# Modulation columns computed by row dot products from transposed weight units, and the first FFN's lead-in reordered around its fifth gate/up block

A Trainium2 kernel in Tile, reviewed for correctness before it was run.

## The reference

~~~python
import math
import jax
import jax.numpy as jnp
from jax import lax
import numpy as np
D_MODEL = 1024
BATCH = 1
SEQ = 256
DEPTH = 2
HEAD_DIM = 64
A_HEADS = 6
B_HEADS = 5
C_HEADS = 5
MIX_WIDTH = (A_HEADS + B_HEADS + C_HEADS) * HEAD_DIM
DILATED_PATTERNS = ((128, 1), (512, 4), (2048, 16))
MLA_Q_RANK = 256
MLA_KV_RANK = 128
MLA_NOPE_DIM = 64
MLA_ROPE_DIM = 32
MLA_V_DIM = HEAD_DIM
IDX_HEADS = 8
IDX_DIM = 64
IDX_ROPE_DIM = 32
TOPK_MAX = 256
D_FF = 2816
MACARON_WEIGHT = 0.5
N_BUCKETS = 32
MAX_DISTANCE = 128
ROPE_THETA = 10000.0
QBLOCK = 128
RMS_EPS = 1e-6
N_MOD = 9
NEG_INF = -1e30
IN_SPLITS = (A_HEADS * HEAD_DIM, A_HEADS * HEAD_DIM, A_HEADS * HEAD_DIM,
             MLA_Q_RANK, MLA_KV_RANK, MLA_ROPE_DIM,
             C_HEADS * HEAD_DIM, C_HEADS * HEAD_DIM, C_HEADS * HEAD_DIM,
             IDX_HEADS * IDX_DIM, IDX_DIM, IDX_HEADS)
IN_WIDTH = sum(IN_SPLITS)
kernel_name = 'hybrid_dilated_mla_dsa_macaron_adaln'
def rmsnorm(x, g):
    xf = x.astype(jnp.float32)
    y = xf * lax.rsqrt(jnp.mean(xf * xf, axis=-1, keepdims=True) + RMS_EPS)
    return (y * g.astype(jnp.float32)).astype(x.dtype)
def modulate(x, shift, scale):
    return x * (1 + scale[:, None, :]) + shift[:, None, :]
def swiglu(x, w_gu, w_down):
    g, u = jnp.split(x @ w_gu, 2, axis=-1)
    return (jax.nn.silu(g) * u) @ w_down
def t5_bucket(dist):
    n = jnp.maximum(dist, 0)
    max_exact = N_BUCKETS // 2
    nf = jnp.maximum(n, 1).astype(jnp.float32)
    large = max_exact + (jnp.log(nf / max_exact) / math.log(MAX_DISTANCE / max_exact)
                         * (N_BUCKETS - max_exact)).astype(jnp.int32)
    large = jnp.minimum(large, N_BUCKETS - 1)
    return jnp.where(n < max_exact, n, large)
def rope(x, pos):
    half = x.shape[-1] // 2
    inv = ROPE_THETA ** (-jnp.arange(half, dtype=jnp.float32) / half)
    ang = pos.astype(jnp.float32)[..., None] * inv
    cos = jnp.cos(ang)[:, :, None, :]
    sin = jnp.sin(ang)[:, :, None, :]
    x1 = x[..., :half].astype(jnp.float32)
    x2 = x[..., half:].astype(jnp.float32)
    return jnp.concatenate([x1 * cos - x2 * sin, x2 * cos + x1 * sin], axis=-1).astype(x.dtype)
def dilated_branch(q, k, v, window, dilation, bias_tab):
    B, T, H, Dh = q.shape
    n = T // dilation
    steps = window // dilation
    n_pad = -(-n // QBLOCK) * QBLOCK
    nb = n_pad // QBLOCK
    def regroup(z):
        z = z.reshape(B, n, dilation, H, Dh).transpose(0, 2, 1, 3, 4)
        z = jnp.pad(z, ((0, 0), (0, 0), (0, n_pad - n), (0, 0), (0, 0)))
        return z.reshape(B, dilation, nb, QBLOCK, H, Dh)
    def band(z):
        prev = jnp.pad(z, ((0, 0), (0, 0), (1, 0), (0, 0), (0, 0), (0, 0)))[:, :, :-1]
        return jnp.concatenate([prev, z], axis=3)
    qb = regroup(q)
    kband = band(regroup(k))
    vband = band(regroup(v))
    logits = jnp.einsum('bdnqhe,bdnkhe->bdnhqk', qb, kband).astype(jnp.float32) * HEAD_DIM ** -0.5
    qi = jnp.arange(QBLOCK)[:, None]
    kj = jnp.arange(2 * QBLOCK)[None, :]
    step = QBLOCK + qi - kj
    bias = bias_tab[t5_bucket(step * dilation)].astype(jnp.float32).transpose(2, 0, 1)
    in_band = (step >= 0) & (step <= steps)
    key_idx = jnp.arange(nb)[:, None, None] * QBLOCK + kj[None] - QBLOCK
    valid = in_band[None] & (key_idx >= 0)
    logits = jnp.where(valid[None, None, :, None], logits + bias, NEG_INF)
    m = jnp.max(logits, axis=-1, keepdims=True)
    p = jnp.exp(logits - m)
    s = jnp.sum(p, axis=-1, keepdims=True)
    o = jnp.einsum('bdnhqk,bdnkhe->bdnqhe', (p / s).astype(v.dtype), vband)
    lse = (m + jnp.log(s))[..., 0]
    o = o.reshape(B, dilation, n_pad, H, Dh)[:, :, :n].transpose(0, 2, 1, 3, 4).reshape(B, T, H, Dh)
    lse = lse.transpose(0, 1, 2, 4, 3).reshape(B, dilation, n_pad, H)[:, :, :n]
    lse = lse.transpose(0, 2, 1, 3).reshape(B, T, H)
    return o, lse
def dilated_attention(q, k, v, bias_tab):
    results = [dilated_branch(q, k, v, w, d, bias_tab) for (w, d) in DILATED_PATTERNS]
    outs = jnp.stack([r[0] for r in results], axis=0).astype(jnp.float32)
    lses = jnp.stack([r[1] for r in results], axis=0)
    wts = jax.nn.softmax(lses, axis=0)
    return jnp.sum(wts[..., None] * outs, axis=0).astype(q.dtype)
def causal_block_attention(q, k, v, scale):
    B, T, H, _ = q.shape
    kpos = jnp.arange(T)
    def one_block(i):
        start = i * QBLOCK
        q_b = lax.dynamic_slice_in_dim(q, start, QBLOCK, axis=1)
        qpos = start + jnp.arange(QBLOCK)
        logits = jnp.einsum('bqhd,bkhd->bhqk', q_b, k).astype(jnp.float32) * scale
        logits = jnp.where(kpos[None, :] <= qpos[:, None], logits, NEG_INF)
        p = jax.nn.softmax(logits, axis=-1)
        return jnp.einsum('bhqk,bkhd->bqhd', p.astype(v.dtype), v)
    out = lax.map(one_block, jnp.arange(T // QBLOCK))
    return out.transpose(1, 0, 2, 3, 4).reshape(B, T, H, v.shape[-1])
def mla_attention(cq, ckv, k_rope_raw, pos, q_norm, w_uq, kv_norm, w_ukv):
    B, T, _ = cq.shape
    q = (rmsnorm(cq, q_norm) @ w_uq).reshape(B, T, B_HEADS, MLA_NOPE_DIM + MLA_ROPE_DIM)
    q = jnp.concatenate([q[..., :MLA_NOPE_DIM], rope(q[..., MLA_NOPE_DIM:], pos)], axis=-1)
    kv = (rmsnorm(ckv, kv_norm) @ w_ukv).reshape(B, T, B_HEADS, MLA_NOPE_DIM + MLA_V_DIM)
    k_nope = kv[..., :MLA_NOPE_DIM]
    v = kv[..., MLA_NOPE_DIM:]
    k_r = rope(k_rope_raw[:, :, None, :], pos)
    k = jnp.concatenate([k_nope, jnp.broadcast_to(k_r, (B, T, B_HEADS, MLA_ROPE_DIM))], axis=-1)
    return causal_block_attention(q, k, v, (MLA_NOPE_DIM + MLA_ROPE_DIM) ** -0.5)
def dsa_attention(q, k, v, iq, ik, iw, pos, ik_norm, bias_tab):
    B, T, H, Dh = q.shape
    n_sel = min(TOPK_MAX, T // 4)
    iq = iq.reshape(B, T, IDX_HEADS, IDX_DIM)
    iq = jnp.concatenate([rope(iq[..., :IDX_ROPE_DIM], pos), iq[..., IDX_ROPE_DIM:]], axis=-1)
    ik = rmsnorm(ik, ik_norm)[:, :, None, :]
    ik = jnp.concatenate([rope(ik[..., :IDX_ROPE_DIM], pos), ik[..., IDX_ROPE_DIM:]], axis=-1)[:, :, 0]
    iw = iw.astype(jnp.float32) * (IDX_HEADS ** -0.5 * IDX_DIM ** -0.5)
    kpos = jnp.arange(T)
    bidx = jnp.arange(B)[:, None, None]
    def one_block(i):
        start = i * QBLOCK
        qpos = start + jnp.arange(QBLOCK)
        iq_b = lax.dynamic_slice_in_dim(iq, start, QBLOCK, axis=1)
        iw_b = lax.dynamic_slice_in_dim(iw, start, QBLOCK, axis=1)
        rel = jax.nn.relu(jnp.einsum('bqhd,bkd->bqhk', iq_b, ik).astype(jnp.float32))
        score = jnp.einsum('bqhk,bqh->bqk', rel, iw_b)
        score = jnp.where(kpos[None, None, :] <= qpos[None, :, None], score, -jnp.inf)
        _, idx = lax.top_k(score, n_sel)
        dist = qpos[None, :, None] - idx
        kg = k[bidx, idx]
        vg = v[bidx, idx]
        q_b = lax.dynamic_slice_in_dim(q, start, QBLOCK, axis=1)
        logits = jnp.einsum('bqhd,bqkhd->bhqk', q_b, kg).astype(jnp.float32) * Dh ** -0.5
        logits = logits + bias_tab[t5_bucket(dist)].astype(jnp.float32).transpose(0, 3, 1, 2)
        logits = jnp.where((dist >= 0)[:, None], logits, NEG_INF)
        p = jax.nn.softmax(logits, axis=-1)
        return jnp.einsum('bhqk,bqkhd->bqhd', p.astype(v.dtype), vg)
    out = lax.map(one_block, jnp.arange(T // QBLOCK))
    return out.transpose(1, 0, 2, 3, 4).reshape(B, T, H, Dh)
def hybrid_mixer(n, pos, rel_bias, w_in, q_norm, w_uq, kv_norm, w_ukv, ik_norm, w_out):
    B, T, _ = n.shape
    offsets = np.cumsum(IN_SPLITS)[:-1].tolist()
    (qa, ka, va, cq, ckv, kr, qc, kc, vc, iq, ik, iw) = jnp.split(n @ w_in, offsets, axis=-1)
    bias_a = rel_bias[:, :A_HEADS]
    bias_c = rel_bias[:, A_HEADS:]
    oa = dilated_attention(qa.reshape(B, T, A_HEADS, HEAD_DIM), ka.reshape(B, T, A_HEADS, HEAD_DIM),
                           va.reshape(B, T, A_HEADS, HEAD_DIM), bias_a)
    ob = mla_attention(cq, ckv, kr, pos, q_norm, w_uq, kv_norm, w_ukv)
    oc = dsa_attention(qc.reshape(B, T, C_HEADS, HEAD_DIM), kc.reshape(B, T, C_HEADS, HEAD_DIM),
                       vc.reshape(B, T, C_HEADS, HEAD_DIM), iq, ik, iw, pos, ik_norm, bias_c)
    o = jnp.concatenate([oa.reshape(B, T, -1), ob.reshape(B, T, -1), oc.reshape(B, T, -1)], axis=-1)
    return o @ w_out
def setup_inputs(seed: int = 0) -> dict:
    key = jax.random.key(seed)
    ks = iter(jax.random.split(key, 32))
    f32 = jnp.float32
    L, D = DEPTH, D_MODEL
    def dense(shape, fan_in, gain=1.0):
        return gain * fan_in ** -0.5 * jax.random.normal(next(ks), shape, f32)
    def norm_gain(shape):
        return 1.0 + 0.05 * jax.random.normal(next(ks), shape, f32)
    x = jax.random.normal(next(ks), (BATCH, SEQ, D), f32)
    c = jax.random.normal(next(ks), (BATCH, D), f32)
    offset = jax.random.randint(next(ks), (BATCH, 1), 0, 4096, dtype=jnp.int32)
    positions = offset + jnp.arange(SEQ, dtype=jnp.int32)[None, :]
    rel_bias = 0.5 * jax.random.normal(next(ks), (N_BUCKETS, A_HEADS + C_HEADS), f32)
    ada_w = dense((L, D, N_MOD * D), D, 0.5)
    ada_b = 0.02 * jax.random.normal(next(ks), (L, N_MOD * D), f32)
    norm_ffn1 = norm_gain((L, D))
    ffn1_w_gu = dense((L, D, 2 * D_FF), D)
    ffn1_w_down = dense((L, D_FF, D), D_FF)
    norm_mix = norm_gain((L, D))
    w_in = dense((L, D, IN_WIDTH), D)
    mla_q_norm = norm_gain((L, MLA_Q_RANK))
    mla_w_uq = dense((L, MLA_Q_RANK, B_HEADS * (MLA_NOPE_DIM + MLA_ROPE_DIM)), MLA_Q_RANK)
    mla_kv_norm = norm_gain((L, MLA_KV_RANK))
    mla_w_ukv = dense((L, MLA_KV_RANK, B_HEADS * (MLA_NOPE_DIM + MLA_V_DIM)), MLA_KV_RANK)
    idx_k_norm = norm_gain((L, IDX_DIM))
    w_out = dense((L, MIX_WIDTH, D), MIX_WIDTH)
    norm_ffn2 = norm_gain((L, D))
    ffn2_w_gu = dense((L, D, 2 * D_FF), D)
    ffn2_w_down = dense((L, D_FF, D), D_FF)
    final_norm = norm_gain((D,))
    return {'x': x, 'c': c, 'positions': positions, 'rel_bias': rel_bias,
            'ada_w': ada_w, 'ada_b': ada_b,
            'norm_ffn1': norm_ffn1, 'ffn1_w_gu': ffn1_w_gu, 'ffn1_w_down': ffn1_w_down,
            'norm_mix': norm_mix, 'w_in': w_in,
            'mla_q_norm': mla_q_norm, 'mla_w_uq': mla_w_uq,
            'mla_kv_norm': mla_kv_norm, 'mla_w_ukv': mla_w_ukv,
            'idx_k_norm': idx_k_norm, 'w_out': w_out,
            'norm_ffn2': norm_ffn2, 'ffn2_w_gu': ffn2_w_gu, 'ffn2_w_down': ffn2_w_down,
            'final_norm': final_norm}
def reference(x, c, positions, rel_bias, ada_w, ada_b, norm_ffn1, ffn1_w_gu, ffn1_w_down,
              norm_mix, w_in, mla_q_norm, mla_w_uq, mla_kv_norm, mla_w_ukv, idx_k_norm,
              w_out, norm_ffn2, ffn2_w_gu, ffn2_w_down, final_norm):
    h = x
    cond = jax.nn.silu(c)
    for l in range(DEPTH):
        mod = cond @ ada_w[l] + ada_b[l]
        (sh1, sc1, g1, sh2, sc2, g2, sh3, sc3, g3) = jnp.split(mod, N_MOD, axis=-1)
        n1 = modulate(rmsnorm(h, norm_ffn1[l]), sh1, sc1)
        h = h + MACARON_WEIGHT * g1[:, None, :] * swiglu(n1, ffn1_w_gu[l], ffn1_w_down[l])
        n2 = modulate(rmsnorm(h, norm_mix[l]), sh2, sc2)
        h = h + g2[:, None, :] * hybrid_mixer(n2, positions, rel_bias, w_in[l], mla_q_norm[l],
                                              mla_w_uq[l], mla_kv_norm[l], mla_w_ukv[l],
                                              idx_k_norm[l], w_out[l])
        n3 = modulate(rmsnorm(h, norm_ffn2[l]), sh3, sc3)
        h = h + MACARON_WEIGHT * g3[:, None, :] * swiglu(n3, ffn2_w_gu[l], ffn2_w_down[l])
    return rmsnorm(h, final_norm)
_drawn_inputs = setup_inputs
def setup_inputs(seed=0):
    import zlib
    import numpy as np
    out = dict(_drawn_inputs(seed))
    spreads = {}
    factors = {'norm_ffn1': 4.571,
     'norm_mix': 3.616,
     'mla_q_norm': 8.0,
     'mla_kv_norm': 8.0,
     'idx_k_norm': 6.095,
     'norm_ffn2': 5.113}
    for name, (base, spread) in spreads.items():
        noise = np.random.default_rng([zlib.crc32(name.encode()), seed]).standard_normal(out[name].shape)
        drawn = base * np.exp(spread * noise) if base else spread * noise
        out[name] = jnp.asarray(drawn.astype(out[name].dtype))
    for name, factor in factors.items():
        out[name] = (out[name] * factor).astype(out[name].dtype)
    return out
~~~

## The kernel before

This version passed the check below.

Parts that the change does not touch are left out, as marked.

~~~python
from contextlib import ExitStack
import numpy as np
import concourse.bass as bass
import concourse.tile as tile
from concourse import mybir
from concourse._compat import with_exitstack
from concourse.masks import make_identity
F32 = mybir.dt.float32
F32R = mybir.dt.float32r
I32 = mybir.dt.int32
AF = mybir.ActivationFunctionType
ALU = mybir.AluOpType
PSUM = bass.MemoryType.PSUM
DRAM = bass.MemoryType.DRAM
P = 128
DEPTH = 2
D = 1024
KD = D // P
T = 256
NT = T // P
DFF = 2816
NB = DFF // 256
HD = 64
AH, BH, CH = 6, 5, 5
EPS = 1e-6
HP = 400
SKEW = 2
FIRST_WOUT = 5
HOLDS = 'pppv'
PIN_AT = 3
TURN_AT = 3
DIRECT = 2
LAG = 100
PIN_DOWN = 4
PIN_WOUT = 1
LEADB = 4
JOB_PARTS = [7, 11, 10, 9]
FIRST_DOWN = {4: [0, 1], 5: [2], 6: [3, 4], 7: [5], 8: [6, 7], 9: [8, 9], 10: [10]}
STEPS = [['a0', 'M0', 'M1', 'q1', 'q2', 'i0', 'q4', 'q3', 'q0', 'b1', 'i2', 'b3', 'a1', 'b0', 'j0', 'i4', 'b4', 'a2', 'i6', 'v0', 'r0', 'b2', 'r1', 'v1', 'h2', 'c0', 'c1', 'j1', 'c2', 'r2', 'c3', 'h0', 'j2', 'h4', 'r3', 'r4', 'j3', 'V0', 'V1', 'r5', 'c4', 'r6', 'j4', 'r7', 'm0', 'j5', 'p2', 'j6', 'z0', 'C0', 'p0', 'w0', 'p1', 'w2', 'w1', 'j7', 'p3', 'w3', 'C4', 'p4', 'C2', 'w4'], ['M0', 'M1', 'q4', 'q2', 'q0', 'q1', 'a0', 'i0', 'i2', 'q3', 'b1', 'a1', 'b0', 'i4', 'a2', 'b4', 'i6', 'b3', 'v0', 'r0', 'j0', 'v1', 'b2', 'h0', 'r1', 'c0', 'r2', 'c1', 'h2', 'c2', 'j1', 'j2', 'j3', 'r3', 'c3', 'h4', 'j4', 'j5', 'r4', 'r5', 'r6', 'r7', 'c4', 'V0', 'V1', 'm0', 'C2', 'z0', 'p0', 'p1', 'C0', 'j6', 'p2', 'C4', 'w0', 'p3', 'w2', 'j7', 'p4', 'w3', 'w4', 'w1']]
RS = 0
SG = 1
PL = 1
TK = 1
IO = 0
EGA = 1
PTB = 4
EN = 5
CB = 6
HB = 5
SCE = 'SV'
HO = 0
RE = 0
DFS = [[1, 2, 2], [1, 2, 1]]
DWS = [[1, 1, 2], [1, 1, 1]]
TICKS = ['abcvVhC', 'abcvVhCw']
DN = 0
NEB = 3
ADA_PLAN = 'G1.SC2.SH2.SC3.SH3,G2,G3.1SC1.1SH1.1SC2,1SH2.1G1.1SC3.1SH3,1G2,1G3'
NEG = -1e30
TOPK = T // 4
IDXH = 8
QA, KA, VA, CQ, CKV, KR, QC, KC, VC, IQ, IK, IW = (
    0, 384, 768, 1152, 1408, 1536, 1568, 1888, 2208, 2528, 3040, 3104)
IN_W = 3112
G1W = 488
SH1, SC1, G1, SH2, SC2, G2, SH3, SC3, G3 = range(9)
MOD_COLS = (SH1, SC1, SH2, SC2, SH3, SC3)
NCOLS = 8 + DEPTH * 24 + DEPTH * len(MOD_COLS) * KD
ROPE_INV = [1.0, 0.5623413324356079, 0.3162277638912201, 0.17782793939113617,
# ... lines 70 to 72 left out
BUCKET_FIRST = [0, 1, 2, 3, 4, 5, 6, 7, 8, 9, 10, 11, 12, 13, 14, 15,
                16, 19, 21, 24, 27, 31, 35, 40, 46, 52, 59, 67, 77, 87, 99, 113]
def ada_unit(l, v, i):
    return ("kc", "ada_w", l, (2 * i, 2 * i + 2), [(v * D, D)])
def ada_cols(l, v, k, nk):
    return ("adT", v, l, (k, k + nk), None)
def lead_unit(name, l, k):
# ... lines 80 to 132 left out
WO_ORDER = [(0, 1), (2, 3), (4, 5), (6, 7)]
class Stream:
    def __init__(self):
        self.units = []
    def add(self, u):
        self.units.append(u)
def spread(n, parts, i):
    return n * (i + 1) // parts - n * i // parts
@with_exitstack
def trunk(ctx, tc, stream, x, cols, rows, positions, rel_bias, ada_b, final_norm, onehot, addc, inv, crow, out, order):
    nc = tc.nc
    V, S, G, SY = nc.vector, nc.scalar, nc.gpsimd, nc.sync
# ... lines 145 to 154 left out
    cst = ctx.enter_context(tc.tile_pool(name="cst", bufs=1))
    wk = ctx.enter_context(tc.tile_pool(name="wk", bufs=2))
    ps = ctx.enter_context(tc.tile_pool(name="ps", bufs=4, space=PSUM))
    dr = ctx.enter_context(tc.tile_pool(name="dr", bufs=1, space=DRAM))
# ... lines 159 to 163 left out
    def load(u, tag="raw", parts=1):
        n = unit_len(u)
        if tag == "raw":
            t = wk.tile([P, 2048], F32, tag="raw", name=nm("raw"), bufs=3)
# ... lines 168 to 176 left out
    def three(tag, name):
        return wk.tile([P, 384], F32, tag=tag, name=name, bufs=NEB)
    def x4(name, dt=F32):
        return wk.tile([P, D], dt, tag="x4", name=name, bufs=8)
    def split(src, big=False):
# ... lines 182 to 184 left out
        else:
            hi = wk.tile([P, 1024], F32R, tag="hi", name=nm("hi"), bufs=6)
            lo = wk.tile([P, 1024], F32R, tag="lo", name=nm("lo"), bufs=6)
# ... lines 188 to 198 left out
    def after(ins, first):
        tc.add_manual_dep(ins.ins, first.ins.name, mybir.DependencyInfo(
# ... lines 201 to 204 left out
    def psB():
        return ps.tile([P, 512], F32, tag="B", name=nm("pb"))
    def psA():
        return ps.tile([P, 512], F32, tag="A", name=nm("pa"))
    def mm3(o, a, b, asl, bsl, first, last):
        ah, al = a
        bh, bl = b
# ... lines 212 to 214 left out
        return i
    def passes(o, t, w, nT, between=None):
        seq = []
        for k in range(KD + PL):
# ... lines 219 to 222 left out
        for i, (k, x, y) in enumerate(seq):
# ... lines 224 to 226 left out
            m = PE.matmul(o, nT[x][:, k, t * P:(t + 1) * P], ws[y][:, cs], start=(i == 0), stop=(i == len(seq) - 1))
            if between and i == 3 * PIN_AT:
                after(m, last_t[0])
    h = []
    for t in range(NT):
        ht = cst.tile([P, D], F32, name=f"h{t}")
        h.append(ht)
    colt = cst.tile([P, NCOLS], F32, name="colt")
# ... lines 235 to 237 left out
    condb = cst.tile([P, D], F32, name="condb")
    SY.dma_start(condb, bass.AP(tensor=crow.tensor, offset=crow.offset, ap=[[0, P], [1, D]]))
    pos_i = cst.tile([P, NT], I32, name="pos_i")
    SY.dma_start(pos_i, positions)
    invt = cst.tile([P, 16], F32, name="invt")
    SY.dma_start(invt, bass.AP(tensor=inv.tensor, offset=inv.offset, ap=[[0, P], [1, 16]]))
    ident = cst.tile([P, P], F32, name="ident")
    make_identity(nc, ident)
    identr = cst.tile([P, P], F32R, name="identr")
    V.tensor_copy(identr, ident)
    ones_f = three("neg", name="ones_f")[:, 0:P]
    V.memset(ones_f, 1.0)
    onec = cst.tile([P, 1], F32, name="onec")
    V.memset(onec, 1.0)
    ones_r = cst.tile([P, P], F32R, name="ones_r")
    V.tensor_copy(ones_r, ones_f)
    mhalf = cst.tile([P, 4], F32, name="mhalf")
    V.memset(mhalf, -0.5)
    mone = cst.tile([P, 2], F32, name="mone")
    V.memset(mone, -1.0)
    invn = cst.tile([P, 3], F32, name="invn")
    for i, w in enumerate((256, 128, 64)):
        V.memset(invn[:, i:i + 1], 1.0 / w)
    cond = cst.tile([P, KD], F32, name="cond")
    S.activation(cond, colt[:, 0:8], AF.Silu)
    S.activation(condb, condb, AF.Silu)
    leadb = cst.tile([P, KD], F32, name="leadb")
    V.scalar_tensor_tensor(leadb, colt[:, 8 + DEPTH * 24 + KD:8 + DEPTH * 24 + 2 * KD], 1.0, colt[:, 8:8 + KD],
                           op0=ALU.add, op1=ALU.mult)
    def rsqrt(dst, src):
        G.tensor_tensor(dst, src, mhalf[:, :src.shape[1]], op=ALU.pow)
    cosf = cst.tile([P, NT, 32], F32, name="cosf")
    sinf = cst.tile([P, NT, 32], F32, name="sinf")
    def rope_tables():
        pos = cst.tile([P, NT], F32, name="pos")
        V.tensor_copy(pos, pos_i)
        a = cst.tile([P, NT, 16], F32, name="rt_a")
        k, kh, kl = three("pe", name="rt_k")[:, 0:96].rearrange("p (i t j) -> i p t j", i=3, t=NT)
        for t in range(NT):
            V.tensor_scalar(a[:, t], invt, pos[:, t:t + 1], None, op0=ALU.mult)
        magic = 1.5 * 2.0 ** 23
        two_pi = 2.0 * np.pi
# ... lines 280 to 285 left out
        c3 = float(np.float32(two_pi - c1 - c2))
        V.tensor_scalar(k, a, 1.0 / two_pi, None, op0=ALU.mult)
        V.tensor_scalar(k, k, magic, None, op0=ALU.add)
        V.tensor_scalar(k, k, -magic, None, op0=ALU.add)
        V.tensor_scalar(kh, k, 1.0 / 4096.0, None, op0=ALU.mult)
        V.tensor_scalar(kh, kh, magic, None, op0=ALU.add)
        V.tensor_scalar(kh, kh, -magic, None, op0=ALU.add)
        V.tensor_scalar(kh, kh, 4096.0, None, op0=ALU.mult)
        V.tensor_sub(kl, k, kh)
        for m, c in ((kh, c1), (kl, c1), (kh, c2), (kl, c2), (k, c3)):
            V.scalar_tensor_tensor(a, m, -c, a, op0=ALU.mult, op1=ALU.add)
        lim = 3.1415925
        V.tensor_scalar(a, a, lim, -lim, op0=ALU.min, op1=ALU.max)
        V.tensor_scalar(k, a, -1.0, None, op0=ALU.mult)
        V.tensor_tensor(kl, a, k, op=ALU.max)
        V.tensor_scalar(kl, kl, -1.0, float(np.pi / 2), op0=ALU.mult, op1=ALU.add)
        S.activation(sinf[:, :, 16:32], a, AF.Sin)
        S.activation(cosf[:, :, 0:16], kl, AF.Sin)
        V.tensor_copy(cosf[:, :, 16:32], cosf[:, :, 0:16])
        V.tensor_scalar(sinf[:, :, 0:16], sinf[:, :, 16:32], -1.0, None, op0=ALU.mult)
    nbias = AH + CH + 1
    biasm = cst.tile([P, nbias, T], F32, name="biasm")
    bias_state = {}
    def bias_rows():
        rb = cst.tile([32, nbias], F32, name="rb")
        V.memset(rb, 0.0)
        G.dma_start(rb[:, 0:AH + CH], rel_bias)
        oh = x4("oh")
        first_dma = G.dma_start(oh[0:32, 0:512], onehot)
        after(first_dma, prior[1])
        g = x4("gtab")
        after(G.dma_start(g[0:nbias, 512:1024], addc), prior[1])
        bias_state["in"] = rb, oh, g
    def bias_store():
        rb, oh, g = bias_state["in"]
        p = psB()
        PE.matmul(p[0:nbias, :], rb, oh[0:32, 0:512], start=True, stop=True)
        V.tensor_add(g[0:nbias, 0:512], p[0:nbias, :], g[0:nbias, 512:1024])
        scr = dr.tile([nbias, 512], F32, name="scr")
        G.dma_start(scr, g[0:nbias, 0:512])
        src = scr[:, :]
        bias_state["rev"] = []
        for q in range(nbias // 4):
            s = x4(nm("brev"))
            G.dma_start(s.rearrange("p (h j) -> p h j", h=4),
                        bass.AP(tensor=src.tensor, offset=src.offset + q * 4 * 512, ap=[[1, P], [512, 4], [1, T]]))
            bias_state["rev"].append(s)
    def bias_flip():
        for q, s in enumerate(bias_state["rev"]):
            v = s.rearrange("p (h j) -> p h j", h=4)
            V.tensor_copy(biasm[:, 4 * q:4 * q + 4, :], bass.AP(tensor=v.tensor, offset=v[:, :, T - 1:T].offset,
                                                               ap=[v.ap[0], [T, 4], [-1, T]]))
    class Ada:
        def __init__(self, l, v):
            self.l, self.v, self.i = l, v, 0
            self.acc = None
        def step(self):
            l, v, i = self.l, self.v, self.i
            gate = v in (G1, G2, G3)
            if i == 0:
                self.acc = wk.tile([P, D], F32, tag="acc", name=nm("acc"), bufs=1)
                if gate:
                    G.memset(self.acc, 0.0)
                    G.dma_start(self.acc[0:1, :], ada_b[l:l + 1, v * D:(v + 1) * D])
            raw = load(ada_unit(l, v, i))
            for kk in range(2):
                k = 2 * i + kk
                src = raw[:, kk * D:(kk + 1) * D]
                if k == 0 and not gate:
                    iv = V.tensor_scalar(self.acc, src, cond[:, 0:1], None, op0=ALU.mult)
                else:
                    iv = V.scalar_tensor_tensor(self.acc, src, cond[:, k:k + 1], self.acc, op0=ALU.mult, op1=ALU.add)
                if hold:
                    after(iv, hold[1])
            self.i += 1
            if self.i == 4:
                self.finish()
        def finish(self):
            l, v, acc = self.l, self.v, self.acc
            if v in (G1, G2, G3):
                hi, lo = split(acc)
                g = wk.tile([P, D], F32, tag="gate", name=nm("gate"), bufs=1)
                for j in range(2):
                    p = psB()
                    js = slice(j * 512, (j + 1) * 512)
                    PE.matmul(p, ones_r, hi[:, js], start=True, stop=False)
                    PE.matmul(p, ones_r, lo[:, js], start=False, stop=True)
                    S.activation(g[:, js], p, AF.Copy, scale=(1.0 if v == G2 else 0.5))
                mods[l, v] = g
                return
            m = wk.tile([P, KD], F32, tag="modc", name=nm("modc"), bufs=8)
            for j in range(2):
                p = psB()
                for k in range(4):
                    PE.transpose(p[:, k * P:(k + 1) * P], acc[:, (4 * j + k) * P:(4 * j + k + 1) * P], ident)
                V.reduce_sum(m[:, 4 * j:4 * j + 4], p.rearrange("p (k q) -> p k q", k=4), axis=mybir.AxisListType.X)
            b = MOD_COLS.index(v)
            b0 = 8 + DEPTH * 24 + (l * len(MOD_COLS) + b) * KD
            V.tensor_add(m, m, colt[:, b0:b0 + KD])
            if v in (SC1, SC2, SC3):
                s = {SC1: 0, SC2: 1, SC3: 2}[v]
                gc = colt[:, 8 + 24 * l + 8 * s:16 + 24 * l + 8 * s]
                V.scalar_tensor_tensor(m, m, 1.0, gc, op0=ALU.add, op1=ALU.mult)
            mods[l, v] = m
    mods = {}
# ... lines 391 to 401 left out
    def rstd_of(t, z):
        ss = wk.tile([P, 4], F32, tag="ss", name=nm("ss"), bufs=4)
        for j in range(2):
            js = slice(j * 512, (j + 1) * 512)
            S.activation(z[:, js], h[t][:, js], AF.Square, scale=1.0 / 32.0, accum_out=ss[:, j:j + 1])
        if RS == 0:
            V.scalar_tensor_tensor(ss[:, 2:3], ss[:, 0:1], EPS, ss[:, 1:2], op0=ALU.add, op1=ALU.add)
        elif RS == 1:
            G.scalar_tensor_tensor(ss[:, 2:3], ss[:, 0:1], EPS, ss[:, 1:2], op0=ALU.add, op1=ALU.add)
        elif RS == 2:
            G.tensor_scalar(ss[:, 2:3], ss[:, 0:1], EPS, None, op0=ALU.add)
            G.tensor_tensor(ss[:, 2:3], ss[:, 2:3], ss[:, 1:2], op=ALU.add)
        elif RS == 3:
            G.tensor_scalar(ss[:, 2:3], ss[:, 0:1], ss[:, 1:2], EPS, op0=ALU.add, op1=ALU.add)
        rsqrt(ss[:, 3:4], ss[:, 2:3])
        return ss[:, 3:4]
    last_t = [None]
    marks = {}
    def norm_z(t):
        z = wk.tile([P, D], F32, tag="tok", name=nm("z"))
        r = rstd_of(t, z)
        for j in range(2):
            js = slice(j * 512, (j + 1) * 512)
            if j == 0:
                marks['z', t] = V.tensor_scalar(z[:, js], h[t][:, js], r, None, op0=ALU.mult)
            else:
                S.activation(z[:, js], h[t][:, js], AF.Copy, scale=r)
        return z
    def norm_a(t):
        z = norm_z(t)
        pp = [psB() for _ in range(2)]
        if t == 0:
            turn(z, pp)
        return z, pp
    def turn(z, pp, behind=None):
        for k in range(KD):
            last_t[0] = PE.transpose(pp[k % 2][:, k // 2 * P:(k // 2 + 1) * P], z[:, k * P:(k + 1) * P], ident)
            if behind and k < 2:
                after(last_t[0], behind)
    def norm_b(t, nT, z, pp, a, sh):
        ts_ = slice(t * P, (t + 1) * P)
        def act(k, dst):
            return S.activation(dst, pp[k % 2][:, k // 2 * P:(k // 2 + 1) * P], AF.Identity, bias=sh[:, k:k + 1], scale=a[:, k:k + 1])
        def dve(k):
            return V.tensor_scalar(z[:, k * P:(k + 1) * P], pp[k % 2][:, k // 2 * P:(k // 2 + 1) * P], a[:, k:k + 1], sh[:, k:k + 1],
                            op0=ALU.mult, op1=ALU.add)
        for k in range(0, KD, 2):
            zz = z[:, k * P:(k + 2) * P].rearrange("p (c t) -> p c t", c=2)
            hs = nT[0][:, k:k + 2, ts_]
            if k < DIRECT and SG:
                act(k, nT[0][:, k, ts_])
                ia = act(k + 1, nT[0][:, k + 1, ts_])
                for i in (k, k + 1):
                    d = dve(i)
                    if SG == 2 and i:
                        after(d, iv)
                    iv = V.tensor_sub(nT[1][:, i, ts_], z[:, i * P:(i + 1) * P], nT[0][:, i, ts_].bitcast(F32))
                continue
            if k < DIRECT:
                act(k, nT[0][:, k, ts_])
                dve(k + 1)
                ia = act(k + 1, nT[0][:, k + 1, ts_])
                dve(k)
            else:
                act(k, z[:, k * P:(k + 1) * P])
                d = dve(k + 1)
                if SG and k == DIRECT:
                    after(d, iv)
                ia = S.copy(hs, zz)
            iv = V.tensor_sub(nT[1][:, k:k + 2, ts_], zz, hs.bitcast(F32))
        marks['v', t] = iv
        marks['a', t] = ia
        return ia, iv
    def mm_pair(p, w, cs, n2, k, first, last):
        i = PE.matmul(p, w[0][:, cs], n2[:, k], start=first, stop=False)
        PE.matmul(p[:, 0:T], w[1][:, cs], n2[:, k, 0], start=False, stop=last)
        return i
    def pair_tile():
        n2 = wk.tile([P, KD, 2, T], F32R, tag="nT", name=nm("nT"), bufs=1)
        return n2[:, :, 0], n2[:, :, 1], n2
    def norm(l, vsc, vsh):
        nT = pair_tile()
        def front():
            with tc.high_priority(offset=HP):
                norm_b(0, nT, *norm_a(0), mods[l, vsc], mods[l, vsh])
            with tc.high_priority(offset=HP - 60):
                return norm_a(1)
        def back(z, pp, m):
            with tc.high_priority(offset=HP - LAG):
                turn(z, pp, m)
                return norm_b(1, nT, z, pp, mods[l, vsc], mods[l, vsh])
        return nT, (front, back)
    def residual(t, j, acc, g):
        z = wk.tile([P, 512], F32, tag="half", name=nm("rz"), bufs=HB)
        js = slice(j * 512, (j + 1) * 512)
        with tc.high_priority(offset=HP):
            V.tensor_tensor(z, acc[t][j], g[:, js], op=ALU.mult)
            V.tensor_add(h[t][:, js], h[t][:, js], z)
    def rowacc(acc, t, js_, a, w, first, last):
        ts_ = slice(t * P, (t + 1) * P)
        r = []
        for x, y in ((0, 0), (0, 1), (1, 0)):
            for j in js_:
                r.append(PE.matmul(acc[t][j], a[x][:, ts_], w[y][:, j * 512:(j + 1) * 512],
                                   start=first and x + y == 0, stop=last and x == 1))
        return r
    def chunk_tile():
        return (wk.tile([P, T], F32R, tag="chh", name=nm("chh"), bufs=CB),
                wk.tile([P, T], F32R, tag="chl", name=nm("chl"), bufs=CB))
    def ffn(l, wgu, wdn, nT, norm_fns, jobs, gate_v, first=False, tail=None):
        acc = [[None, None], [None, None]]
        gu_units_, dn_units_, act = {}, {}, {}
        def get_gu(b):
            if b not in gu_units_:
                if b and (IO == 2 or IO == 1 and b == 1):
                    r = [load(gu_unit(wgu, l, b, side)) for side in range(2)]
                    w = [split(r[i % 2][:, i // 2 * 1024:(i // 2 + 1) * 1024]) for i in range(4)]
                    gu_units_[b] = (w[0::2], w[1::2])
                else:
                    gu_units_[b] = tuple(split_unit(load(gu_unit(wgu, l, b, side)), 2048) for side in range(2))
            return gu_units_[b]
        def gu_mm(ps2, f, between=None):
            gg, uu = get_gu(f // 2)
            for i, w in enumerate((gg[f % 2], uu[f % 2])):
                for k in range(KD):
                    if between and 8 * i + k == TK:
                        between(m)
                    cs = slice(k * P, (k + 1) * P)
                    if len(ps2) == 2:
                        m = mm_pair(ps2[i], w, cs, nT[2], k, k == 0, k == KD - 1)
                    else:
                        m = mm3(ps2[0][:, i * T:(i + 1) * T], w, (nT[0][:, k], nT[1][:, k]), (slice(None), cs), slice(None),
                                k == 0, k == KD - 1)
        def gu_rows(t, between):
            p = psB()
            ws = [w for side in get_gu(0) for w in side]
            passes(p, t, lambda k: (ws[k // 2], slice((k % 2) * 512, (k % 2 + 1) * 512)), nT, between)
            return row_act(p)
        def row_act(p):
            sil = three("neg", name=nm("sil"))[:, 0:T]
            S.activation(sil, p[:, 0:256], AF.Silu)
            pr = three("pe", name=nm("pr"))[:, 0:T]
            V.tensor_tensor(pr, sil, p[:, 256:512], op=ALU.mult)
            return pr
        def lead():
            m = {}
            for v in (SC1, SH1):
                m[v] = mods[0, v] = wk.tile([P, KD], F32, tag="modc", name=nm("modc"), bufs=8)
            raws = {}
            def fetch(k):
                raws[k] = [load(ada_cols(0, v, k, 1), "x4") for v in (SC1, SH1)] + [load(lead_unit(wgu, l, k))]
            def dot(src, dst, scale, first):
                V.tensor_tensor_reduce(out=src, in0=src, in1=condb, op0=ALU.mult, op1=ALU.add, scale=scale, scalar=first,
                                       accum_out=dst)
            fetch(0)
            zT = [biasm[:, 4 * j:4 * j + 4, :] for j in range(2)]
            for t in range(NT):
                z = norm_z(t)
                for j in range(2):
                    p = psA()
                    for k in range(4):
                        PE.transpose(p[:, k * P:(k + 1) * P], z[:, (4 * j + k) * P:(4 * j + k + 1) * P], ident)
                    pv = p.rearrange("p (k q) -> p k q", k=4)
                    dst = zT[j][:, :, t * P:(t + 1) * P]
                    S.copy(dst, pv) if j else V.tensor_copy(dst, pv)
            banks = None
            ws = {0: split_unit(raws[0][2], 2048)}
            for k in range(KD):
                if k + 1 < KD:
                    fetch(k + 1)
                sc, sh, _ = raws[k]
                col = 8 + DEPTH * 24 + k
                a, b = m[SC1][:, k:k + 1], m[SH1][:, k:k + 1]
                dot(sc, a, colt[:, 8 + k:9 + k], leadb[:, k:k + 1])
                dot(sh, b, 1.0, colt[:, col:col + 1])
                src = zT[k // 4][:, k % 4]
                S.activation(nT[0][:, k], src, AF.Identity, bias=b, scale=a)
                tmp = three("neg", name=nm("zm"))[:, 0:T]
                S.activation(tmp, src, AF.Identity, bias=b, scale=a)
                V.tensor_sub(nT[1][:, k], tmp, nT[0][:, k].bitcast(F32))
                if banks is None:
                    banks = [[(psB if i < 2 else psA)() for _ in range(NT)] for i in range(LEADB)]
                for x, y in ((0, 0), (1, 0), (0, 1)):
                    for i in range(LEADB):
                        for t in range(NT):
                            PE.matmul(banks[i][t], nT[x][:, k, t * P:(t + 1) * P],
                                      ws[k][i // 2][y][:, (i % 2) * 512:(i % 2 + 1) * 512],
                                      start=(k == 0 and x + y == 0), stop=(k == KD - 1 and y == 1))
                if k + 1 < KD:
                    ws[k + 1] = split_unit(raws[k + 1][2], 2048)
            with tc.high_priority(offset=HP):
                for i in range(LEADB):
                    pr = [row_act(p) for p in banks[i]]
                    p = psB()
                    for f in range(2):
                        for t in range(NT):
                            PE.transpose(p[:, (2 * f + t) * P:(2 * f + t + 1) * P], pr[t][:, f * P:(f + 1) * P], ident)
                    for f in range(2):
                        if i == LEADB - 1:
                            ch = [wk.tile([P, T], F32R, tag="pT", name=nm("cht"), bufs=PTB) for _ in range(2)]
                        else:
                            ch = chunk_tile()
                        pf = p[:, f * T:(f + 1) * T]
                        S.copy(ch[0], pf)
                        V.tensor_sub(ch[1], pf, ch[0].bitcast(F32))
                        act[2 * i + f] = ch
        def gu_act(ps2, f):
            ch = chunk_tile()
            if len(ps2) == 2:
                sil = three("neg", name=nm("sil"))[:, 0:T]
                pr = three("pe", name=nm("pr"))[:, 0:T]
                for c, p in zip((sil, pr), ps2):
                    S.copy(c, p[:, T:2 * T])
                    V.tensor_add(c, c, p[:, 0:T])
                    if c is sil:
                        S.activation(sil, sil, AF.Silu)
                V.tensor_tensor(pr, sil, pr, op=ALU.mult)
            else:
                pr = row_act(ps2[0])
            act[f] = ch
            return [S.copy(ch[0], pr), V.tensor_sub(ch[1], pr, ch[0].bitcast(F32))]
        def down(f, t, js_):
            return rowacc(acc, t, js_, act[f], dn_units_[f // 2][f % 2], f == 0, f == 2 * NB - 1)
        def rows_act(m=None):
            for f in range(2):
                with tc.high_priority(offset=HP):
                    p = psB()
                    for t in range(NT):
                        i = PE.transpose(p[:, t * P:(t + 1) * P], pr[t][:, f * P:(f + 1) * P], ident)
                        if m:
                            after(i, m)
                    act[f] = chunk_tile()
                    S.copy(act[f][0], p[:, 0:T])
                    V.tensor_sub(act[f][1], p[:, 0:T], act[f][0].bitcast(F32))
        def block(b):
            for f in (2 * b, 2 * b + 1):
                p = [psB() for _ in range(1 if first or b == NB - 1 else 2)]
                gu_mm(p, f, rows_act if f == 2 else None)
                with tc.high_priority(offset=HP):
                    prior[:] = gu_act(p, f)
        def load_dn(b):
            dn_units_[b] = split_unit(load(dn_unit(wdn, l, b)), 2048, b >= NB - 2)
        def open_acc():
            for t in range(NT):
                for j in range(2):
                    acc[t][j] = psA()
        def down_block(b):
            for f in (2 * b, 2 * b + 1):
                for t in range(NT):
                    down(f, t, range(2))
        if first:
            lead()
            open_acc()
            for b in range(LEADB, NB):
                now = FIRST_DOWN[b]
                load_dn(now[0])
                get_gu(b)
                if now[0] < NB - SKEW:
                    down_block(now[0])
                block(b)
                for d in now[1:]:
                    load_dn(d)
                    if d < NB - SKEW:
                        down_block(d)
                jobs.run()
                if b in (5, 6, 8):
                    {5: bias_rows, 6: bias_store, 8: bias_flip}[b]()
                if b == 5:
                    rope_tables()
        else:
            zp = norm_fns[0]()
            first_holds()
            get_gu(0)
            iav = []
            pr = [gu_rows(0, lambda m: iav.extend(norm_fns[1](*zp, m))), gu_rows(1, None)]
            for b in range(NB):
                if b < 2:
                    hold[:] = iav
                get_gu(b)
                if b == 0:
                    get_gu(1)
                else:
                    block(b)
                load_dn(b)
                if b < jobs.parts:
                    jobs.run()
                hold.clear()
                if b == 1:
                    open_acc()
# ... lines 691 to 695 left out
        for t in range(NT):
            for j in range(2):
                for f in range(2 * (NB - SKEW), 2 * NB):
                    r = down(f, t, [j])
                    if t == 1 and end or t == 0 and j == 1 and f >= 2 * NB - PIN_DOWN:
                        after(r[0], end[0])
                if t == 0:
                    end[:] = r[-1:]
                residual(t, j, acc, mods[l, gate_v])
    def rope_inplace(xv, t, g, eng=None):
        E = eng or V
        if eng is None:
            ta = three("neg", name=nm("ta"))
            tb = three("pe", name=nm("tb"))
        else:
            ta = three("pe", name=nm("tab"))
            tb = ta[:, 192:384]
        t1 = ta[:, 0:32 * g].rearrange("p (g d) -> p g d", g=g)
        t2 = tb[:, 0:32 * g].rearrange("p (g d) -> p g d", g=g)
        E.tensor_tensor(t1, xv, cosf[:, t, None, :].to_broadcast([P, g, 32]), op=ALU.mult)
        E.tensor_tensor(t2[:, :, 0:16], xv[:, :, 16:32], sinf[:, t, None, 0:16].to_broadcast([P, g, 16]), op=ALU.mult)
        E.tensor_tensor(t2[:, :, 16:32], xv[:, :, 0:16], sinf[:, t, None, 16:32].to_broadcast([P, g, 16]), op=ALU.mult)
        E.tensor_tensor(xv, t1, t2, op=ALU.add)
    def mixer(l, nT, norm_fns, jobs):
        sl = slice(None)
        gains = wk.tile([P, 512], F32, tag="half", name=nm("gains"), bufs=HB)[:, 0:448]
        SY.dma_start(gains, bass.AP(tensor=rows.tensor, offset=rows.offset + l * 448, ap=[[0, P], [1, 448]]))
        def tok_proj(p, t, ws, w0, width):
            k = 0
# ... lines 725 to 733 left out
        def kc_split(units):
            ws = []
            for u in units:
                n = unit_len(u)
                nk = u[3][1] - u[3][0]
                for w in split_unit(load(u), n):
                    ws.append((w, nk // 2))
            return ws, n // nk
        def tok_full(t, units_ws, width, between=None):
            p = psA()
            if units_ws is w1:
                passes(p[:, 0:width], t, lambda k: (units_ws[k // 2][0], slice((k % 2) * width, (k % 2 + 1) * width)), nT,
                       between)
                return p
            tok_proj(p[:, 0:width], t, units_ws, lambda i: slice(i * width, (i + 1) * width), width)
# ... lines 749 to 754 left out
        for t in range(NT):
            p = tok_full(t, w1, wd1, (lambda m: norm_fns[1](*zp, m)) if t == 0 else None)
            st = wk.tile([P, 12], F32, tag="st", name=nm("st"), bufs=2)
            cc = wk.tile([P, 488], F32, tag="cc", name=nm("cc"), bufs=2)
            for i, (a, b) in enumerate(((0, 256), (256, 384), (384, 448))):
                S.activation(cc[:, a:b], p[:, a:b], AF.Square, accum_out=st[:, i:i + 1])
            V.tensor_tensor(st[:, 3:6], st[:, 0:3], invn, op=ALU.mult)
            V.tensor_scalar(st[:, 6:9], st[:, 3:6], EPS, None, op0=ALU.add)
            rsqrt(st[:, 9:12], st[:, 6:9])
            for i, (a, b) in enumerate(((0, 256), (256, 384), (384, 448))):
                V.scalar_tensor_tensor(cc[:, a:b], p[:, a:b], st[:, 9 + i:10 + i], gains[:, a:b],
                                       op0=ALU.mult, op1=ALU.mult)
            S.copy(cc[:, 448:480], p[:, 448:480])
            S.activation(cc[:, 480:488], p[:, 480:488], AF.Copy, scale=float(IDXH ** -0.5 * HD ** -0.5))
            rope_inplace(bass.AP(tensor=cc.tensor, offset=cc[:, 384:385].offset, ap=[cc[:, 384:385].ap[0], [64, 2], [1, 32]]), t, 2)
            cqk.append(cc)
            rep = three("neg", name=nm("rep"))[:, 0:P].rearrange("p (a b) -> p a b", a=2)
# ... lines 772 to 775 left out
        for t in range(NT):
            tk = wk.tile([P, D], F32, tag="tok", name=nm("iqq"))
# ... lines 778 to 801 left out
        work = wk.tile([P, 384], F32, tag="work", name=nm("work"), bufs=1)
        msk = wk.tile([P, 384], F32R, tag="msk", name=nm("msk"), bufs=1)
# ... lines 804 to 816 left out
        def topk_round(r):
            m8 = wk.tile([P, 2, 8], F32, tag="m8", name=nm("m8"), bufs=1)
# ... lines 819 to 884 left out
        DF, DW, TICK = DFS[l], DWS[l], TICKS[l]
# ... lines 886 to 895 left out
        def head(kind, n, p, v, hv, bias, hout, ptbank=psB):
            neg = three("neg", name=nm("neg"))
            sm = wk.tile([P, 6], F32, tag="sm", name=nm("sm"), bufs=4)
# ... lines 899 to 916 left out
        def finish_head(kind, pe, ptbank, hout, v, hv):
# ... lines 918 to 923 left out
            if hout == AH + BH - 1:
                pT = wk.tile([P, 512], F32, tag="half", name=nm("pT"), bufs=HB)[:, 0:384]
            else:
                pT = wk.tile([P, 384], F32, tag="pT", name=nm("pT"), bufs=PTB)
# ... lines 928 to 948 left out
        def qk_headB(hh):
# ... lines 950 to 953 left out
            qk = wk.tile([P, 512], F32, tag="half", name=nm("qkB"), bufs=HB)[0:96, :]
# ... lines 955 to 1027 left out
    def load_final():
        final.append(wk.tile([P, D], F32, tag="acc", name="fn", bufs=1))
# ... lines 1030 to 1041 left out
    for t in range(NT):
        z = wk.tile([P, D], F32, tag="tok", name=nm("fz"))
# ... lines 1044 to 1057 left out
def build(order, arrays, out_shape):
    import concourse.bacc as bacc
    nc = bacc.Bacc("TRN2", target_bir_lowering=False, num_devices=1)
    aps = {n: nc.dram_tensor(f"in_{n}_dram", s, mybir.dt.from_np(np.dtype(t)), kind="ExternalInput").ap()
           for n, (s, t) in arrays.items()}
    o = nc.dram_tensor("out_0_dram", out_shape, F32, kind="ExternalOutput").ap()
# ... lines 1064 to 1067 left out
_STREAM_LEN = DEPTH * (D * 9 * D + 2 * (D * 2 * DFF + DFF * D) + D * IN_W + D * D + 256 * 480 + 128 * 640)
# ... lines 1069 to 1099 left out
~~~

## The change

The shift and scale vectors of the adaLN modulation are now taken from transposed weight units. One multiply-reduce per 128 columns replaces the accumulate, the eight PE transposes and the reduction. In the first FFN, the gated products of the four lead blocks are parked in two `x4` tiles, so that their PSUM banks free early and the PE can start block 4 at once. The transposes of the parked products of the first three lead blocks are then slipped between the two halves of block 4, and the first down-projection unit is loaded there.

~~~diff
--- before.py
+++ after.py
@@ -334,37 +334,47 @@
         for q, s in enumerate(bias_state["rev"]):
             v = s.rearrange("p (h j) -> p h j", h=4)
             V.tensor_copy(biasm[:, 4 * q:4 * q + 4, :], bass.AP(tensor=v.tensor, offset=v[:, :, T - 1:T].offset,
                                                                ap=[v.ap[0], [T, 4], [-1, T]]))
+    def dot(src, dst, scale, first):
+        return V.tensor_tensor_reduce(out=src, in0=src, in1=condb, op0=ALU.mult, op1=ALU.add, scale=scale, scalar=first,
+                                      accum_out=dst)
     class Ada:
         def __init__(self, l, v):
             self.l, self.v, self.i = l, v, 0
             self.acc = None
         def step(self):
+            (self.row_step if self.v in (G1, G2, G3) else self.col_step)()
+            self.i += 1
+            if self.i == 4:
+                self.finish()
+        def row_step(self):
             l, v, i = self.l, self.v, self.i
-            gate = v in (G1, G2, G3)
             if i == 0:
                 self.acc = wk.tile([P, D], F32, tag="acc", name=nm("acc"), bufs=1)
-                if gate:
-                    G.memset(self.acc, 0.0)
-                    G.dma_start(self.acc[0:1, :], ada_b[l:l + 1, v * D:(v + 1) * D])
+                G.memset(self.acc, 0.0)
+                G.dma_start(self.acc[0:1, :], ada_b[l:l + 1, v * D:(v + 1) * D])
             raw = load(ada_unit(l, v, i))
             for kk in range(2):
                 k = 2 * i + kk
-                src = raw[:, kk * D:(kk + 1) * D]
-                if k == 0 and not gate:
-                    iv = V.tensor_scalar(self.acc, src, cond[:, 0:1], None, op0=ALU.mult)
-                else:
-                    iv = V.scalar_tensor_tensor(self.acc, src, cond[:, k:k + 1], self.acc, op0=ALU.mult, op1=ALU.add)
+                iv = V.scalar_tensor_tensor(self.acc, raw[:, kk * D:(kk + 1) * D], cond[:, k:k + 1], self.acc,
+                                            op0=ALU.mult, op1=ALU.add)
                 if hold:
                     after(iv, hold[1])
-            self.i += 1
-            if self.i == 4:
-                self.finish()
+        def col_step(self):
+            i = self.i
+            if i == 0:
+                self.m = wk.tile([P, KD], F32, tag="modc", name=nm("modc"), bufs=8)
+            raw = load(ada_cols(self.l, self.v, 2 * i, 2))
+            for kk in range(2):
+                k = 2 * i + kk
+                iv = dot(raw[:, kk * D:(kk + 1) * D], self.m[:, k:k + 1], 1.0, 0.0)
+                if hold:
+                    after(iv, hold[1])
         def finish(self):
-            l, v, acc = self.l, self.v, self.acc
+            l, v = self.l, self.v
             if v in (G1, G2, G3):
-                hi, lo = split(acc)
+                hi, lo = split(self.acc)
                 g = wk.tile([P, D], F32, tag="gate", name=nm("gate"), bufs=1)
                 for j in range(2):
                     p = psB()
                     js = slice(j * 512, (j + 1) * 512)
@@ -372,14 +382,9 @@
                     PE.matmul(p, ones_r, lo[:, js], start=False, stop=True)
                     S.activation(g[:, js], p, AF.Copy, scale=(1.0 if v == G2 else 0.5))
                 mods[l, v] = g
                 return
-            m = wk.tile([P, KD], F32, tag="modc", name=nm("modc"), bufs=8)
-            for j in range(2):
-                p = psB()
-                for k in range(4):
-                    PE.transpose(p[:, k * P:(k + 1) * P], acc[:, (4 * j + k) * P:(4 * j + k + 1) * P], ident)
-                V.reduce_sum(m[:, 4 * j:4 * j + 4], p.rearrange("p (k q) -> p k q", k=4), axis=mybir.AxisListType.X)
+            m = self.m
             b = MOD_COLS.index(v)
             b0 = 8 + DEPTH * 24 + (l * len(MOD_COLS) + b) * KD
             V.tensor_add(m, m, colt[:, b0:b0 + KD])
             if v in (SC1, SC2, SC3):
@@ -512,9 +517,9 @@
         acc = [[None, None], [None, None]]
         gu_units_, dn_units_, act = {}, {}, {}
         def get_gu(b):
             if b not in gu_units_:
-                if b and (IO == 2 or IO == 1 and b == 1):
+                if first and b == LEADB:
                     r = [load(gu_unit(wgu, l, b, side)) for side in range(2)]
                     w = [split(r[i % 2][:, i // 2 * 1024:(i // 2 + 1) * 1024]) for i in range(4)]
                     gu_units_[b] = (w[0::2], w[1::2])
                 else:
@@ -536,12 +541,13 @@
             p = psB()
             ws = [w for side in get_gu(0) for w in side]
             passes(p, t, lambda k: (ws[k // 2], slice((k % 2) * 512, (k % 2 + 1) * 512)), nT, between)
             return row_act(p)
-        def row_act(p):
+        def row_act(p, pr=None):
             sil = three("neg", name=nm("sil"))[:, 0:T]
             S.activation(sil, p[:, 0:256], AF.Silu)
-            pr = three("pe", name=nm("pr"))[:, 0:T]
+            if pr is None:
+                pr = three("pe", name=nm("pr"))[:, 0:T]
             V.tensor_tensor(pr, sil, p[:, 256:512], op=ALU.mult)
             return pr
         def lead():
             m = {}
@@ -549,11 +555,8 @@
                 m[v] = mods[0, v] = wk.tile([P, KD], F32, tag="modc", name=nm("modc"), bufs=8)
             raws = {}
             def fetch(k):
                 raws[k] = [load(ada_cols(0, v, k, 1), "x4") for v in (SC1, SH1)] + [load(lead_unit(wgu, l, k))]
-            def dot(src, dst, scale, first):
-                V.tensor_tensor_reduce(out=src, in0=src, in1=condb, op0=ALU.mult, op1=ALU.add, scale=scale, scalar=first,
-                                       accum_out=dst)
             fetch(0)
             zT = [biasm[:, 4 * j:4 * j + 4, :] for j in range(2)]
             for t in range(NT):
                 z = norm_z(t)
@@ -588,24 +591,33 @@
                                       ws[k][i // 2][y][:, (i % 2) * 512:(i % 2 + 1) * 512],
                                       start=(k == 0 and x + y == 0), stop=(k == KD - 1 and y == 1))
                 if k + 1 < KD:
                     ws[k + 1] = split_unit(raws[k + 1][2], 2048)
+            prods = [x4(nm("prods")) for _ in range(2)]
+            for f in range(2 * LEADB - 2):
+                act[f] = chunk_tile()
             with tc.high_priority(offset=HP):
                 for i in range(LEADB):
-                    pr = [row_act(p) for p in banks[i]]
-                    p = psB()
-                    for f in range(2):
-                        for t in range(NT):
-                            PE.transpose(p[:, (2 * f + t) * P:(2 * f + t + 1) * P], pr[t][:, f * P:(f + 1) * P], ident)
-                    for f in range(2):
-                        if i == LEADB - 1:
-                            ch = [wk.tile([P, T], F32R, tag="pT", name=nm("cht"), bufs=PTB) for _ in range(2)]
-                        else:
-                            ch = chunk_tile()
-                        pf = p[:, f * T:(f + 1) * T]
-                        S.copy(ch[0], pf)
-                        V.tensor_sub(ch[1], pf, ch[0].bitcast(F32))
-                        act[2 * i + f] = ch
+                    for t, p in enumerate(banks[i]):
+                        c = (i % 2 * NT + t) * T
+                        row_act(p, prods[i // 2][:, c:c + T])
+            return prods
+        def lead_turn(prods, i):
+            with tc.high_priority(offset=HP):
+                p = psB()
+                for f in range(2):
+                    for t in range(NT):
+                        c = (i % 2 * NT + t) * T + f * P
+                        PE.transpose(p[:, (2 * f + t) * P:(2 * f + t + 1) * P], prods[i // 2][:, c:c + P], ident)
+                for f in range(2):
+                    if i == LEADB - 1:
+                        ch = [wk.tile([P, T], F32R, tag="pT", name=nm("cht"), bufs=PTB) for _ in range(2)]
+                    else:
+                        ch = act[2 * i + f]
+                    pf = p[:, f * T:(f + 1) * T]
+                    S.copy(ch[0], pf)
+                    V.tensor_sub(ch[1], pf, ch[0].bitcast(F32))
+                    act[2 * i + f] = ch
         def gu_act(ps2, f):
             ch = chunk_tile()
             if len(ps2) == 2:
                 sil = three("neg", name=nm("sil"))[:, 0:T]
@@ -632,14 +644,16 @@
                             after(i, m)
                     act[f] = chunk_tile()
                     S.copy(act[f][0], p[:, 0:T])
                     V.tensor_sub(act[f][1], p[:, 0:T], act[f][0].bitcast(F32))
-        def block(b):
+        def block(b, between=None):
             for f in (2 * b, 2 * b + 1):
                 p = [psB() for _ in range(1 if first or b == NB - 1 else 2)]
                 gu_mm(p, f, rows_act if f == 2 else None)
                 with tc.high_priority(offset=HP):
                     prior[:] = gu_act(p, f)
+                if between:
+                    between(f % 2)
         def load_dn(b):
             dn_units_[b] = split_unit(load(dn_unit(wdn, l, b)), 2048, b >= NB - 2)
         def open_acc():
             for t in range(NT):
@@ -649,17 +663,28 @@
             for f in (2 * b, 2 * b + 1):
                 for t in range(NT):
                     down(f, t, range(2))
         if first:
-            lead()
+            prods = lead()
+            get_gu(LEADB)
             open_acc()
+            def between(i):
+                if i == 0:
+                    for j in range(LEADB - 1):
+                        lead_turn(prods, j)
+                    load_dn(0)
+                else:
+                    lead_turn(prods, LEADB - 1)
+            block(LEADB, between)
             for b in range(LEADB, NB):
                 now = FIRST_DOWN[b]
-                load_dn(now[0])
-                get_gu(b)
+                if b > LEADB:
+                    load_dn(now[0])
+                    get_gu(b)
                 if now[0] < NB - SKEW:
                     down_block(now[0])
-                block(b)
+                if b > LEADB:
+                    block(b)
                 for d in now[1:]:
                     load_dn(d)
                     if d < NB - SKEW:
                         down_block(d)
~~~

## The check

The check is the build for the chip, then a run in the instruction-level simulator with its race detector on. The run must end, and the outputs must be finite and agree with the reference within bounds. The ways it can end:

A. it passes
B. a data race: two accesses to the same memory (SBUF, PSUM or DRAM) that nothing orders, a PSUM bank conflict among them
C. a semaphore race: a wait that different increments can meet, or an increment or clear that is not ordered with a wait and can change what the wait sees
D. deadlock or hang: instructions wait on each other for ever, whether the build finds the cycle, the simulator stops, or the run times out
E. NaN or inf turns up in an output or on the way
F. wrong values: finite, but they differ from the reference by more than the check allows
G. a read of memory that was never written or still holds another tile's data, or an access out of bounds
H. the build refuses the kernel: no space, an operand or instruction that the hardware rules do not allow, or a check of the builder such as low-precision accumulation
I. the chip stops the program with an error

## The review, before the run

**Chunk slots (`chh`/`chl`, `bufs=CB`, 6).** This is the riskiest place. `act[f] = chunk_tile()` for f = 0..5 reserves nothing, because a slot is taken at the first write.
- The write order is now 8 (`gu_act` in `block(LEADB, between)`), then 0, 1, 2, 3, 4, 5 (`lead_turn` 0..2), then 9. That makes eight tiles before `down_block(0)` stands in the code, against six slots.
- Slots go to 8, 0, 1, 2, 3, 4. Tile 5 waits for 0, and tile 9 waits for 1. Both are freed by `down_block(0)`.
- `down_block(0)` reads `act[0]` and `act[1]`, already written, and `dn_units_[0]`, loaded in `between(0)`. It writes four `psA` banks, free once `row_act` has read `banks[2]` and `banks[3]`. None of this needs tile 5 or 9, so the scheduler can issue these matmuls while the copy into tile 5 waits. There is no cycle.
- Later, down blocks 1 and 2 free 2..5. Tiles 8..11 are then live, block 6 brings the count to six, and `down_block(4)` frees 8 and 9. The count never passes six again.

**Split slots (`hi`/`lo`, 6 each).** `get_gu(4)` takes four pairs and `load_dn(0)` two, exactly six. `load_dn(1)` takes the pairs that f = 8 and f = 9 release. `raw` has 3 slots for two gate/up units and one down unit, each released by its splits.

**PSUM.** The lead holds all eight banks. `row_act` drains them into `prods` without needing a bank. The `B` order is then f = 8, turns 0, 1, 2, f = 9, turn 3. Turn 2 may keep its bank while tile 5 waits, which leaves three banks, enough for f = 9 and turn 3.

**`prods`.** Two of the eight `x4` slots are used, after the 16 lead fetch tiles are finished. Offsets `(i % 2 * NT + t) * T` give 0, 256, 512 and 768, covering all 1024 columns of `prods[i // 2]`. `lead_turn` reads the same offset plus `f * P` and writes `p` columns `(2 * f + t) * P`, as before. Every column read has been written. The later bias tables need five `x4` tiles, which fit beside these two.

**`pT`.** Turn 3 takes four tiles of `PTB` = 4, freed by `down_block(3)`, as before.

**Block 4 flow.** `block(LEADB, between)` runs once, and `if b > LEADB` guards the repeats. `dn_units_[0]` exists before `down_block(0)`. `act[6]` and `act[7]` exist before `down_block(3)`. In the new `get_gu` branch, `w[0::2]` and `w[1::2]` restore (gate halves, up halves), the same structure as `split_unit`.

**Column modulation.** `ada_cols(l, v, 2 * i, 2)` gives two blocks of 1024, filling the 2048-wide `raw` tile. Four units of 2048 keep the stream length. `dot` sums row p of block k against `condb`, which is column k·128+p of the modulation, the layout the old transposes produced. All eight columns of `self.m` are written before `V.tensor_add(m, m, ...)`. `condb` lives in `cst` and is never overwritten after its Silu. Whether the unseen packer lays out `nk` = 2 correctly is not visible, but the unit carries v, l and the k range.

**`dot` operands.** `scale=1.0, scalar=0.0` are immediates; the lead already used an immediate scale. The in-place output only destroys `raw` data that is not read again. The result is returned, so `after(iv, hold[1])` pins a Vector instruction behind a Vector instruction, as before.

**`modc`, 8 slots.** It is taken earlier now, at the first dot. Twelve tiles are made in all. The ninth, `1SC2`, comes long after the lead's `SC1` is dead, and the tenth to twelfth reuse dead tiles likewise.

**Numerics.** The fp32 summation order changes by about 1e-6 relative. A flipped top-k choice is possible but unlikely.

**Least trust:** the eight chunk tiles against six slots around block 4.

Chances: A 81%, B 2%, C 1%, D 8%, E 1%, F 4%, G 1%, H 2%, I 0%.

Forecast: A.

## The result

The version passed the check. It also gave the right result on a Trainium2 chip.

## Why

The run shows that this version builds, passes the simulator check and is right on a chip. No run of a variant is shown, so each slip below is not run.

**Chunk tiles.** `act[f] = chunk_tile()` in `lead` reserves no slot, since a slot is taken at the first write. The write order is:
- f = 8, from the first `gu_act` of `block(LEADB, between)`;
- 0 to 5, from `lead_turn` 0 to 2;
- 9, from the second `gu_act`.

With `CB` = 6, the first six hold all slots, and tiles 5 and 9 have to wait. In code order the waiters stand in `block(LEADB, between)` and the releasing reads stand behind them in `down_block(0)`. That is safe because those reads need only `act[0]`, `act[1]`, `dn_units_[0]` and the `open_acc` banks. None of these depends on tile 5 or 9, so the scheduler can place the matmuls first.

Had the turns, and all the down blocks after them, been moved behind block 6, tiles 8 to 13 would have filled the slots. The write of tile 0 would then stand after theirs and before every down block. It would wait for slots that only down blocks 4 to 6 free. Those stand behind `down_block(0)`, which needs tile 0, and add into the same banks. That would be a cycle.

**Split pairs.** The new branch of `get_gu` makes four pairs and `load_dn(0)` two, which is the six that `hi` and `lo` hold. So `dn_units_[0]` need not wait for f = 9. `w[0::2]` is the two halves of `r[0]` and `w[1::2]` those of `r[1]`. Swapping the index arithmetic would mix gate and up weights and give wrong values.

**PSUM banks.** The lead fills four `B` and four `A` banks. `row_act(p, prods[i // 2][:, c:c + T])` empties each into SBUF, which needs no new bank. The transposes of `lead_turn` then take `B` banks in turn. A turn that waits for tile 5 keeps one bank, and three remain for f = 9 and turn 3.

**Parked products.** Writer and reader use the same base, `(i % 2 * NT + t) * T`. The reader adds `f * P`. The bases 0, 256, 512 and 768 tile the 1024 columns without overlap. A base without the `i % 2` term would let an odd lead block overwrite an even one.

**Down-projection start.** `rowacc` starts the accumulation at `f == 0`. `down_block(0)` remains the first down block, so no partial sum is overwritten.

**Modulation columns.** `dot` sums a row of the transposed unit against `condb`, as the lead already did for `SC1` and `SH1` in the version that passed. `col_step` passes 0.0 as the first value because `finish` adds the bias with `V.tensor_add(m, m, colt[:, b0:b0 + KD])`. Passing the bias column there, as the lead does for the shift, would have counted it twice. The in-place output destroys only `raw` columns that nothing reads again.

**Operand rules.** Both inputs of `dot` are full 128-partition SBUF tiles, so they start in the same quadrant. The VectorE page of the Trainium skill ties its two-instruction hang to inputs that start in different ones.

The evidence does not show the order the scheduler chose, nor whether tile 5 really had to wait. The packing of `adT` units with two blocks is in lines left out; the right result says that it fits. How close any top-k choice came to flipping is not shown either.

## On a chip

A simulator pass alone leaves open what the chip gives. The ScalarE page of the Trainium skill says that table results are not fp32-exact, and the top-k choice could turn on small differences. Here the chip run gave the right result, which closes that for the inputs run and no further.

## The review in hindsight

The forecast was right. The deciding step was the count at the chunk slots: "That makes eight tiles before `down_block(0)` stands in the code, against six slots", followed by the check that `down_block(0)` "needs tile 5 or 9" in no operand. An overcommitted pool looks like a deadlock. Asking what the releasing instruction itself needs is what settled it.

The bank count beside it was also needed. It covered the case in which a waiting turn keeps its `B` bank, and found three banks left.

One small imprecision has no consequence. "`load_dn(1)` takes the pairs that f = 8 and f = 9 release" asks for more than is needed. It takes two pairs, and f = 8 alone reads two, `w[0]` and `w[1]`.

The review left the `adT` packing as unseen rather than assuming it. The doubt was fair, since those lines are left out.

## What to carry to other kernels

When work is moved ahead of the code that releases a pool's slots, list the tiles in the order of their first writes and find each one that must wait. Then check every operand of the instructions that free its slot (tiles, weight splits and banks) and what those operands depend on in turn. If any of them depends on the waiting write, and nothing else can free a slot for it, having more tiles than slots is a deadlock. When a reduction is replaced by one with an initial value, check that the bias is added exactly once.
